# A change to a kernel

A Trainium2 kernel in raw Bass. Each change is traced through the code before it is run; then its result is given, and at the end why.

## The inputs

From the reference program:

~~~python
D_MODEL = 1024
BATCH = 1
SEQ = 1024
DEPTH = 1
N_HEADS = 8
HEAD_DIM = 64
N_KV_HEADS = 2
GROUP = N_HEADS // N_KV_HEADS
ATTN_WIDTH = N_HEADS * HEAD_DIM
KV_WIDTH = 2 * N_KV_HEADS * HEAD_DIM
N_NSA_BRANCHES = 3
CMP_BLOCK = 32
CMP_STRIDE = 16
CMP_HIDDEN = 64
SEL_BLOCK = 64
SEL_TOP_N = 16
WINDOW = 512
Q_BLOCK = 128
POOL_GROUPS = 4
POOL_GROUP_DIM = 128
POOL_WIDTH = POOL_GROUPS * POOL_GROUP_DIM
POOL_WINDOWS = (2, 4, 8, 16)
N_MIXERS = 2
D_FF = 4 * D_MODEL
IN_WIDTH = ATTN_WIDTH + N_NSA_BRANCHES * KV_WIDTH + N_NSA_BRANCHES * N_HEADS + POOL_WIDTH + N_MIXERS * D_MODEL
EPS = 1e-6
NEG = -1e30
FORCE = 1e6
kernel_name = "nsa_pool_gated_hybrid"
_drawn_inputs = setup_inputs
def setup_inputs(seed: int = 0) -> dict:
    key = jax.random.key(seed)
    ks = jax.random.split(key, 16)
    def nrm(k, shape, fan_in):
        return jax.random.normal(k, shape, jnp.float32) * (fan_in ** -0.5)
    def gain(k, shape):
        return 1.0 + 0.02 * jax.random.normal(k, shape, jnp.float32)
    return {
        "x": jax.random.normal(ks[0], (BATCH, SEQ, D_MODEL), jnp.float32),
        "norm1_g": gain(ks[1], (DEPTH, D_MODEL)),
        "w_in": nrm(ks[2], (DEPTH, D_MODEL, IN_WIDTH), D_MODEL),
        "cmp_pe": 0.02 * jax.random.normal(ks[3], (DEPTH, 2, CMP_BLOCK, HEAD_DIM), jnp.float32),
        "cmp_w1": nrm(ks[4], (DEPTH, 2, CMP_BLOCK, HEAD_DIM, CMP_HIDDEN), CMP_BLOCK * HEAD_DIM),
        "cmp_w2": nrm(ks[5], (DEPTH, 2, CMP_HIDDEN, HEAD_DIM), CMP_HIDDEN),
        "w_attn_proj": nrm(ks[6], (DEPTH, ATTN_WIDTH, D_MODEL), ATTN_WIDTH),
        "w_pool": nrm(ks[7], (DEPTH, POOL_GROUPS, POOL_GROUP_DIM, POOL_GROUP_DIM), POOL_GROUP_DIM),
        "pool_scale": gain(ks[8], (DEPTH, POOL_WIDTH)),
        "w_pool_proj": nrm(ks[9], (DEPTH, POOL_WIDTH, D_MODEL), POOL_WIDTH),
        "w_out": nrm(ks[10], (DEPTH, D_MODEL, D_MODEL), D_MODEL),
        "norm2_g": gain(ks[11], (DEPTH, D_MODEL)),
        "w_ff1": nrm(ks[12], (DEPTH, D_MODEL, D_FF), D_MODEL),
        "w_ff2": nrm(ks[13], (DEPTH, D_FF, D_MODEL), D_FF),
        "final_g": gain(ks[14], (D_MODEL,)),
    }
def setup_inputs(seed=0):
    import zlib
    import numpy as np
    out = dict(_drawn_inputs(seed))
    spreads = {}
    factors = {'norm1_g': 4.742,
     'cmp_pe': 200.0,
     'pool_scale': 18.338,
     'norm2_g': 13.312,
     'final_g': 23.653}
    for name, (base, spread) in spreads.items():
        noise = np.random.default_rng([zlib.crc32(name.encode()), seed]).standard_normal(out[name].shape)
        drawn = base * np.exp(spread * noise) if base else spread * noise
        out[name] = __import__('jax').numpy.asarray(drawn.astype(out[name].dtype))
    for name, factor in factors.items():
        out[name] = (out[name] * factor).astype(out[name].dtype)
    return out
~~~

## The kernel

This version passes the check below. Parts that the changes do not touch are left out, as marked.

~~~python
import concourse.bass as bass
from concourse import mybir
from contextlib import ExitStack
def hybrid_trunk(nc, x, norm1_g, w_in, cmp_pe, cmp_w1, cmp_w2, w_attn_proj, w_pool, pool_scale,
                 w_pool_proj, w_out, norm2_g, w_ff1, w_ff2, final_g, out):
    f32 = mybir.dt.float32
    f32r = mybir.dt.float32r
    ALU = mybir.AluOpType
    ACT = mybir.ActivationFunctionType
    P = 128
    S, D = x.shape[1], x.shape[2]
    KT = D // P
# ... lines 13 to 36 left out
    PAIRS = FF // (2 * P)
    RP = 2
    ROUNDS = PAIRS // RP
    I_B11, I_B21, I_T2, I_T1, I_T3, I_B22, I_T4, N_PROD = 0, 1, 2, 3, 4, 5, 6, 7
# ... lines 41 to 57 left out
    with ctx:
# ... lines 59 to 205 left out
        for part in range(2):
            for j in range(HK):
                for name in ("A11", "A12", "A22", "S1", "S2", "S3", "S4"):
                    if j < HK - 1 or name in ("A11", "S3"):
                        home = free_tiles.pop(0)
                    elif name in ("A12", "S1", "S2"):
# ... lines 212 to 215 left out
                    if part and name in ("S1", "S2", "S3", "S4"):
# ... lines 217 to 224 left out
        for q in range(RP):
            for c, name in enumerate(("A11", "A12", "A22", "S1", "S2", "S3", "S4")):
                for part in range(2):
                    hid[name, q, part] = at(f"h{name}_{q}_{part}", [P, HALF], hid_homes[q][2 * c + part], f32r)
                if name in ("S1", "S2", "S3", "S4"):
# ... lines 230 to 235 left out
        RING = 4
        ring_hi = [at(f"ring_hi{c}", [P, HK, P], WHI + TILE * ((2 + c) % RING), f32r) for c in range(RING)]
        ring_lo = [at(f"ring_lo{c}", [P, HK, P], WLO + TILE * ((2 + c) % RING), f32r) for c in range(RING)]
        b11, b12, b21, b22 = (raw[c][:] for c in range(4))
        source = {I_B11: b11, I_B21: b21, I_T2: t2[:], I_T1: b11, I_T3: b12, I_B22: b22, I_T4: t2[:]}
# ... lines 241 to 342 left out
        def last_done(c):
            return 2 * N5 + DONE_ROUND * (ROUNDS - 1) + RP * N_PROD + c + 1
# ... lines 345 to 352 left out
        N_LAST = item(ROUNDS - 1, RP * N_PROD)
# ... lines 354 to 357 left out
        def weights_of(g):
            if g >= N_LAST + RING:
                return last_hi[:, g - N_LAST - RING], last_lo[:, g - N_LAST - RING]
            return ring_hi[g % RING][:], ring_lo[g % RING][:]
# ... lines 362 to 365 left out
        HID_AT = {I_T2: 0, I_T3: 1, I_B22: 2, I_T4: 3}
        HID_NAME = ("A11", "A22", "A12", "S1")
        HID_LO = ("A11", "A22", "A12", "S2", "S1", "S3", "S4")
# ... lines 369 to 374 left out
        HI_ORDER = [(name, j) for j in range(HK) for name in ("A11", "S3")] + \
                   [(name, j) for j in range(HK) for name in ("A12", "A22", "S1", "S2", "S4")]
        LO_ORDER = [(name, j) for j in range(HK) for name in ("A11", "S3")] + \
                   [(name, j) for j in range(HK) for name in ("A12", "S2", "S1", "S4", "A22")]
        RAW_ORDER = [("S3", j) for j in range(HK)] + [(name, j) for j in range(HK) for name in ("S1", "S2", "S4")]
        PRODUCTS = (("A11", "X"), ("A12", "Z"), ("S2", "X"), ("S1", "Y"), ("S3", "X"), ("S4", "Y"), ("A22", "X"))
# ... lines 381 to 399 left out
        def _(sp):
# ... lines 401 to 420 left out
            def load_unit(n):
                if n < N1:
                    load(n, w_in_u[:, :, bass.ds(proj_col(n), P)], n % 2)
                elif n < N3:
# ... lines 425 to 578 left out
            def load_down(m, split):
                sp.wait_ge(w_lo, split)
                sp.dma_start(raw_dn[m % 4][:], w_ff2_u[:, HK * (ROUNDS - 1):HK * ROUNDS, m * P:(m + 1) * P]).then_inc(dn_in[m % 4], 16)
            N_SETS = SETS * (ROUNDS - 1) + RP
# ... lines 583 to 587 left out
            for n in range(1, N_SETS):
# ... lines 589 to 595 left out
                sp.wait_ge(w_lo, past + I_B22 + 1)
                load_set(n, 3)
            for m in range(KT):
                load_down(m, N5 + N_LAST - N_PROD + (I_T3, I_T3, I_T4, I_T4)[m] + 1 if m < 4 else N5 + N_LAST + m - 4 + 1)
# ... lines 600 to 605 left out
            for b in range(4):
                for e in range(2):
                    sp.wait_ge(added[b][e], 16 * QUADS * (ROUNDS - 1))
# ... lines 609 to 620 left out
        def _(pool):
# ... lines 622 to 685 left out
            for r in range(ROUNDS - 1):
# ... lines 687 to 697 left out
        def _(act):
# ... lines 699 to 891 left out
            def item_hi(g):
                n, i = divmod(g, N_PROD)
                if g < N_LAST:
                    if i in (I_B11, I_B21):
                        act.wait_ge(up_in[2 * i], 16 * (n + 1))
                    if i == I_B22:
                        act.wait_ge(up_in[3], 16 * (n + 1))
                    if i in (I_T1, I_T2, I_T3, I_T4):
                        act.wait_ge(t_ready, 4 * n + {I_T1: 1, I_T2: 2, I_T3: 3, I_T4: 4}[i])
# ... lines 901 to 905 left out
                elif g < RING:
                    act.wait_ge(u_done, 2 * N5)
                elif g < N_LAST + RING:
                    act.wait_ge(u_done, item_done(g - RING))
# ... lines 910 to 912 left out
            def op_high(name, j):
                dst = ops[name, j, 0][:]
                if name in ("S1", "S2", "S4"):
                    act.wait_ge(op_raw, RAW_ORDER.index((name, j)) + 1)
                    nc.scalar.activation(dst, raws[name, j][:], ACT.Copy).then_inc(op_hi, 1)
                elif name == "S3":
                    act.wait_ge(op_raw, RAW_ORDER.index((name, j)) + 1)
                    nc.scalar.activation(dst, raws[name, j][:], ACT.Copy, scale=g2[:, j:j + 1]).then_inc(op_hi, 1)
                else:
                    m, h = {"A11": (j, 0), "A12": (j + HK, 0), "A22": (j + HK, 1)}[name]
                    act.wait_ge(res[h], m + 1)
                    nc.scalar.activation(dst, xT[:, m, h * HALF:(h + 1) * HALF], ACT.Copy, scale=g2[:, m:m + 1]).then_inc(op_hi, 1)
            def pre_product(j):
                nc.scalar.activation(raws["S1", j][:], xT[:, j, HALF:], ACT.Copy, scale=g2[:, j:j + 1]).then_inc(pre_ready, 1)
            COPY_AT = {0: (0, "X"), I_T2: (1, "X"), I_T1: (2, "Y"), I_T4: (3, "X")}
            def copy_up(p, i):
                r, q = divmod(p, RP)
                b, which = COPY_AT[i]
                act.wait_ge(u_done, up_done(p, i))
                if r:
                    act.wait_ge(added[b][q], 16 * QUADS * r)
                nc.scalar.activation(sums[b][q][:], up_bank(p, which), ACT.Copy).then_inc(copied, 1)
            def square_x(m, h):
                act.wait_ge(sq_sum, 2 * m + h)
                nc.scalar.activation(sqt[:], xT[:, m, h * HALF:(h + 1) * HALF], ACT.Square).then_inc(sq_ready, 1)
            for m in range(KT):
                n = N4 + m
                if m < KT - 1:
                    split_hi(n + 1, (n + 1) % 2, raw_need(n + 1))
                else:
                    item_hi(0)
                    item_hi(1)
                j = m % HK
                if m < HK:
                    op_high("A11", j)
                    act.wait_ge(res[1], m + 1)
                    if j < HK - 1:
                        pre_product(j)
                    op_high("S3", j)
                else:
                    op_high("A12", j)
                    if j == HK - 1:
                        pre_product(j)
                    square_x(m, 0)
                    op_high("A22", j)
                    if j == HK - 1:
                        item_hi(2)
                    for name in ("S1", "S2"):
                        op_high(name, j)
                    if j == HK - 1:
                        item_hi(3)
                        copy_up(0, 0)
                    op_high("S4", j)
                    square_x(m, 1)
            def copy_down(r, d, i, e):
                b, which = COPY_AT[i]
                act.wait_ge(u_done, down_done(r, d, i, e))
                if d:
                    act.wait_ge(added[b][e], 16 * (QUADS * r + d))
                else:
                    act.wait_ge(hid_sum, 4 * (RP * r + e + 1))
                    act.wait_ge(hid_lo, hid_counts(RP * r + e)[0] + 3)
                nc.scalar.activation(sums[b][e][:], down_bank(r, d, which, e), ACT.Copy).then_inc(copied, 1)
            def hidden_hi(p, c):
                t = sums[SUM_TILE[c]][p % RP][:]
                act.wait_ge(relued, 4 * p + c + 1)
                nc.scalar.activation(t, t, ACT.Square).then_inc(squared, 1)
                if c < 3 or p >= PAIRS - RP:
                    if p == 1 and c == 0:
                        act.wait_ge(st_res, 16 * HALVES)
                    act.wait_ge(squared, 4 * p + c + 1)
                    nc.scalar.activation(hid[HID_NAME[c], p % RP, 0][:], t, ACT.Copy).then_inc(hid_hi, 1)
            def hidden_sums_hi(p, names):
                for name in names:
                    act.wait_ge(hid_sum, 4 * p + ("S1", "S2", "S4", "S3").index(name) + 1)
                    nc.scalar.activation(hid[name, p % RP, 0][:], hid_raw[name, p % RP][:], ACT.Copy).then_inc(hid_hi, 1)
            def root2_of():
                for h in range(2):
                    act.wait_ge(ms_done, 2)
                    nc.scalar.activation(inv2[:, h * HALF:(h + 1) * HALF], psU[:, 2 + h], ACT.Sqrt, scale=1.0 / D, bias=epsb[:]).then_inc(root2, 1)
            for r in range(ROUNDS):
                for k in range(SETS if r < ROUNDS - 1 else RP):
                    p, d = RP * r + k, k - RP
                    for i in range(N_PROD):
                        g = item(r, N_PROD * k + i)
                        tail = i == 0 and 1 <= k <= RP and r < ROUNDS - 1
# ... lines 999 to 1010 stand in the diff
                        if p == 0 and i == I_T2:
# ... lines 1012 to 1018 stand in the diff
                cols = slice(h * HALF, (h + 1) * HALF)
                act.wait_ge(res[h], KT + m + 1)
                if m and (i - 2) % KT and i >= 2:
                    act.wait_ge(fin_add, (i - 2) - (i - 2) // KT)
                nc.scalar.activation(sqf[:, i % 2] if m else sqs[:, h], xF[:, m, cols], ACT.Square).then_inc(fin_sq, 1)
                act.wait_ge(fin_sq, i + 1)
                if i < HALVES - 1:
                    nc.scalar.activation(xF[:, m, cols], xF[:, m, cols], ACT.Copy, scale=gf[:, m:m + 1]).then_inc(fin_x, 1)
            def root_f(h):
                act.wait_ge(fin_ss, h + 1)
                nc.scalar.activation(msq[:, 4 * h:4 * h + 4], sum_bank(h), ACT.Sqrt, scale=1.0 / D, bias=epsb[:]).then_inc(fin_rms, 1)
            def result(t):
                act.wait_ge(fin_r, t // 4 + 1)
                act.wait_ge(fin_t, TURNS.index(t) + 1)
                if t >= 4:
                    act.wait_ge(st_out[t % 4], 32)
                for c in range(2):
                    nc.scalar.activation(ost[:, t % 4, c * HALF:(c + 1) * HALF], fin_half(t, c), ACT.Copy,
                                         scale=msq[:, t:t + 1]).then_inc(fin_o[1], 1)
            for m in range(RING, KT):
                item_hi(N_LAST + m)
            for i in range(HALVES):
                square_f(i)
                if i == KT + 1:
                    root_f(0)
                if i in (KT + 3, KT + 5):
                    result(i - KT - 2)
            root_f(1)
            for t in (5, 7):
                result(t)
        @block.vector
        def _(dve):
            count = [0]
            def link(ins):
                count[0] += 1
                ins.then_inc(chain_v, 1)
                dve.wait_ge(chain_v, count[0])
            def split_lo(n, slot):
                dve.wait_ge(w_hi, n + 1)
                nc.vector.tensor_tensor(wlo[:, slot], wraw[:, slot], whi[:, slot].bitcast(f32), ALU.subtract).then_inc(w_lo, 1)
            def split_lo_gate(n, slot):
                dve.wait_ge(w_hi, n + 1)
                nc.vector.tensor_tensor(whi[:, slot, :, 32:32 + NG], wraw[:, slot, :, 0:NG], whi[:, slot, :, 0:NG].bitcast(f32),
                                        ALU.subtract).then_inc(w_lo, 1)
            def normalize(t):
                dve.wait_ge(rms_ready, t + 1)
                nc.vector.reciprocal(msq[:, t:t + 1], msq[:, t:t + 1]).then_inc(rstd_ready, 1)
                dve.wait_ge(rstd_ready, t + 1)
                xs = xt[:, t, :].rearrange("p (h n) -> p h n", h=2)
                nc.vector.scalar_tensor_tensor(out=xs, in0=xs, scalar=msq[:, t:t + 1], in1=g1b,
                                               op0=ALU.mult, op1=ALU.mult).then_inc(xs_ready, 1)
            def h_low(t):
                for q in range(2):
                    dve.wait_ge(h_hi, 2 * t + q + 1)
                    last = nc.vector.tensor_tensor(alo[:, 4 * q:4 * q + 4, t * P:(t + 1) * P],
                                                   turn_bank(t, q).rearrange("p (k t) -> p k t", k=4),
                                                   ahi[:, 4 * q:4 * q + 4, t * P:(t + 1) * P].bitcast(f32), ALU.subtract)
                last.then_inc(h_lo, 1)
            dve.wait_ge(consts, 2)
            dve.wait_ge(g1_ps, 1)
            for t in range(3):
                normalize(t)
            h_low(0)
            normalize(3)
            h_low(1)
            h_low(2)
            split_lo(0, 0)
            h_low(3)
            normalize(4)
            normalize(5)
            split_lo(1, 1)
            h_low(4)
            normalize(6)
            h_low(5)
            normalize(7)
            h_low(6)
            dve.wait_ge(gain_t, 1)
            nc.vector.tensor_copy(gcol[:], psU[:, 3, 0:GAINS]).then_inc(gain_ready, 1)
            h_low(7)
            def evac_proj(n, slot, col, reuse=None):
# ... lines 1099 to 1165 left out
            for n in range(N1):
                if n + 1 == U_GATE:
                    split_lo_gate(n + 1, (n + 1) % 2)
                elif n:
# ... lines 1170 to 1351 left out
            def combine(g):
                n, i = divmod(g, N_PROD)
                if g >= N_LAST or i > I_T1:
                    return
                if i == 0:
                    dve.wait_ge(up_in[1], 16 * (n + 1))
                    nc.vector.tensor_tensor(b11, b12, b11, ALU.subtract).then_inc(t_ready, 1)
                elif i == 1:
                    dve.wait_ge(t_ready, 4 * n + 1)
                    dve.wait_ge(up_in[3], 16 * (n + 1))
                    nc.vector.tensor_tensor(t2[:], b11, b22, ALU.subtract).then_inc(t_ready, 1)
                elif i == 2:
                    nc.vector.tensor_tensor(b12, b22, b12, ALU.subtract).then_inc(t_ready, 1)
                else:
                    dve.wait_ge(t_ready, 4 * n + 2)
                    nc.vector.tensor_tensor(t2[:], b21, t2[:], ALU.add).then_inc(t_ready, 1)
            def op_rawly(name, j):
                m = j + HK
                dst = raws[name, j][:]
                if name == "S3":
                    nc.vector.tensor_tensor(dst, xT[:, j, 0:HALF], xT[:, j, HALF:], ALU.subtract).then_inc(op_raw, 1)
                    return
                if name == "S1":
                    dve.wait_ge(pre_ready, j + 1)
                    src, other, col, op1 = xT[:, m, HALF:], dst, m, ALU.add
                elif name == "S2":
                    dve.wait_ge(op_raw, RAW_ORDER.index(("S1", j)) + 1)
                    src, other, col, op1 = xT[:, j, 0:HALF], raws["S1", j][:], j, ALU.subtract
                else:
                    dve.wait_ge(op_raw, RAW_ORDER.index(("S2", j)) + 1)
                    src, other, col, op1 = xT[:, m, 0:HALF], raws["S2", j][:], m, ALU.add
                nc.vector.scalar_tensor_tensor(out=dst, in0=src, scalar=g2[:, col:col + 1], in1=other,
                                               op0=ALU.mult, op1=op1).then_inc(op_raw, 1)
            def op_low(name, j):
                dve.wait_ge(op_hi, HI_ORDER.index((name, j)) + 1)
                hi, lo = ops[name, j, 0][:].bitcast(f32), ops[name, j, 1][:]
                if name in ("S1", "S2", "S4"):
                    nc.vector.tensor_tensor(lo, raws[name, j][:], hi, ALU.subtract).then_inc(op_lo, 1)
                    return
                if name == "S3":
# ... lines 1392 to 1408 left out
            for m in range(KT):
# ... lines 1410 to 1412 left out
                else:
                    item_lo(0)
                    combine(0)
# ... lines 1416 to 1421 left out
                if m < HK:
                    op_rawly("S3", j)
                    dve.wait_ge(op_raw, j + 1)
                    op_low("S3", j)
                    continue
                if j == HK - 1:
                    combine(1)
                op_rawly("S1", j)
                op_rawly("S2", j)
                if j == HK - 1:
                    item_lo(2)
                    combine(2)
                op_rawly("S4", j)
                op_low("S2", j)
                if j == HK - 1:
                    item_lo(3)
                    combine(3)
                op_low("S1", j)
                op_low("S4", j)
                op_low("A22", j)
                add_square(m, 1)
            def norm2_factor(h):
                cols = slice(h * HALF, (h + 1) * HALF)
                dve.wait_ge(root2, h + 1)
                nc.vector.reciprocal(inv2[:, cols], inv2[:, cols]).then_inc(inv_ready, 1)
            SUM_BANK = ("Z", "X", "Y", "X")
            def add_up(p, i):
                c = SUM_AT[i]
                t = sums[SUM_TILE[c]][p % RP][:]
                dve.wait_ge(copied, copied_up(p, (0, 2, 1)[c]))
                dve.wait_ge(u_done, up_done(p, i))
                nc.vector.tensor_tensor(t, up_bank(p, SUM_BANK[c]), t, ALU.add).then_inc(summed, 1)
            def relu(p, c):
                r, q = divmod(p, RP)
                t = sums[SUM_TILE[c]][q][:]
                if not p:
                    dve.wait_ge(inv_ready, 1 + c % 2)
                if c == 3:
                    dve.wait_ge(u_done, up_done(p, I_T4))
                    if r:
                        dve.wait_ge(added[3][q], 16 * QUADS * r)
                    src = up_bank(p, "X")
                else:
                    dve.wait_ge(summed, summed_up(p, c))
                    src = t
                nc.vector.scalar_tensor_tensor(out=t, in0=src, scalar=0.0, in1=inv2[:, tokens(c)], op0=ALU.max,
                                               op1=ALU.mult).then_inc(relued, 1)
            def hidden_lo(p, c):
                name = HID_NAME[c]
                done = hid_counts(p)[0] + c + 1
                dve.wait_ge(hid_hi, done)
                nc.vector.tensor_tensor(hid[name, p % RP, 1][:], sums[SUM_TILE[c]][p % RP][:],
                                        hid[name, p % RP, 0][:].bitcast(f32), ALU.subtract).then_inc(hid_lo, 1)
            def hidden_sums(p, names):
                q = p % RP
                a11, a12, a22, a21 = (sums[b][q][:] for b in range(4))
                s1, s2, s3, s4 = (hid_raw[name, q][:] for name in ("S1", "S2", "S3", "S4"))
                for name in names:
                    if name == "S1":
                        dve.wait_ge(squared, 4 * p + 4)
                        nc.vector.tensor_tensor(s1, a21, a22, ALU.add).then_inc(hid_sum, 1)
                    elif name == "S2":
                        dve.wait_ge(hid_sum, 4 * p + 1)
                        nc.vector.tensor_tensor(s2, a11, s1, ALU.subtract).then_inc(hid_sum, 1)
                    elif name == "S3":
                        nc.vector.tensor_tensor(s3, a11, a21, ALU.subtract).then_inc(hid_sum, 1)
                    else:
                        dve.wait_ge(hid_sum, 4 * p + 2)
                        nc.vector.tensor_tensor(s4, a12, s2, ALU.add).then_inc(hid_sum, 1)
            def hidden_sums_lo(p, names):
                q = p % RP
                for name in names:
                    dve.wait_ge(hid_hi, hid_count(p, name))
                    nc.vector.tensor_tensor(hid[name, q, 1][:], hid_raw[name, q][:], hid[name, q, 0][:].bitcast(f32),
                                            ALU.subtract).then_inc(hid_lo, 1)
            def add_down(r, d, i, e):
                c = SUM_AT[i]
                t = sums[SUM_TILE[c]][e][:]
                dve.wait_ge(copied, copied_down(r, d, (0, 2, 1)[c], e))
                dve.wait_ge(u_done, down_done(r, d, i, e))
                nc.vector.tensor_tensor(t, down_bank(r, d, SUM_BANK[c], e), t, ALU.add).then_inc(summed, 1)
            for r in range(ROUNDS):
                for k in range(SETS if r < ROUNDS - 1 else RP):
                    p, d = RP * r + k, k - RP
                    for i in range(N_PROD):
                        g = item(r, N_PROD * k + i)
# ... lines 1508 to 1515 stand in the diff
                        if k < RP and i in SUM_AT:
                            if i != I_T4:
                                add_up(p, i)
                            if p == 0 and i == I_T3:
                                relu(p, 0)
                            if p or i != I_B21:
                                relu(p, SUM_AT[i])
                        if k < RP and i == I_T4:
                            hidden_lo(p, 2)
                        if k >= RP and i in SUM_AT and i != I_T4:
                            for e in range(2):
# ... lines 1527 to 1533 stand in the diff
                        if tail:
                            hidden_sums_lo(p - 1, ("S3", "S4"))
                        if p == 0 and i in (I_T2, I_T1):
                            norm2_factor(i == I_T1)
                        if k < RP and i == (I_T2 if p else I_T3):
                            hidden_lo(p, 0)
                        if k < RP and i == I_T3:
                            hidden_lo(p, 1)
                        if k < RP and i == I_T4 and r == ROUNDS - 1:
                            hidden_lo(p, 3)
            def add_square_f(i):
                h, m = divmod(i, KT)
                if m:
                    dve.wait_ge(fin_sq, i + 1)
                    if m > 1:
                        dve.wait_ge(fin_add, i - h - 1)
                    nc.vector.tensor_tensor(sqs[:, h], sqs[:, h], sqf[:, i % 2], ALU.add).then_inc(fin_add, 1)
            def inverse_f(h):
                dve.wait_ge(fin_rms, h + 1)
                nc.vector.reciprocal(msq[:, 4 * h:4 * h + 4], msq[:, 4 * h:4 * h + 4]).then_inc(fin_r, 1)
                dve.wait_ge(fin_r, h + 1)
            def result(t):
                dve.wait_ge(fin_t, TURNS.index(t) + 1)
                if t >= 4:
                    dve.wait_ge(st_out[t % 4], 32)
                for c in range(2):
                    nc.vector.tensor_scalar(ost[:, t % 4, c * HALF:(c + 1) * HALF], fin_half(t, c), msq[:, t:t + 1], None,
                                            ALU.mult).then_inc(fin_o[0], 1)
            for m in range(RING, KT):
                item_lo(N_LAST + m)
            for i in range(HALVES):
                m, h = i % KT, i // KT
                cols = slice(h * HALF, (h + 1) * HALF)
                if i == HALVES - 1:
                    add_square_f(i - 1)
                dve.wait_ge(ld_res[i % 4], 16 * (i // 4 + 1))
                dve.wait_ge(u_done, last_done(i))
                nc.vector.tensor_tensor(xF[:, m, cols], psU[:, i % 4], xF[:, m, cols], ALU.add).then_inc(res[h], 1)
                if 0 < i < HALVES - 1:
                    add_square_f(i - 1)
                if i == KT + 2:
                    inverse_f(0)
                if i in (KT + 3, KT + 5):
                    result(i - KT - 3)
            dve.wait_ge(res[1], 2 * KT)
            dve.wait_ge(fin_add, 2 * (KT - 1) - 1)
            nc.vector.tensor_scalar(sqf[:, 0], xF[:, KT - 1, HALF:], gf[:, KT - 1:KT], None, ALU.mult).then_inc(fin_last, 1)
            inverse_f(1)
            for t in (4, 6):
                result(t)
        @block.tensor
        def _(pe):
            def three(ps, slot, k, w, hi, lo, cols, start, stop):
                nc.tensor.matmul(ps, whi[:, slot, w], hi[:, k, cols], start=start, stop=False)
                nc.tensor.matmul(ps, whi[:, slot, w], lo[:, k, cols], start=False, stop=False)
                return nc.tensor.matmul(ps, wlo[:, slot, w], hi[:, k, cols], start=False, stop=stop)
            def unit(n, slot, hi, lo, bank, before):
                pe.wait_ge(w_lo, n + 1)
                for h in range(2):
                    part(h, 0, KT, slot, hi, lo, bank, before)
            def part(h, k0, k1, slot, hi, lo, bank, before=None):
                for k in range(k0, k1):
                    if before:
                        before(h, k)
                    last = three(psU[:, bank + h], slot, k, k, hi, lo, slice(h * HALF, (h + 1) * HALF), k == 0, k == KT - 1)
                if k1 == KT:
                    last.then_inc(u_done, 1)
            pe.wait_ge(consts, 1)
            def keep_clock(n):
                for _ in range(n):
                    nc.tensor.matmul(psU[:, 0, 0:P], ident[:], ones[:], start=True, stop=True)
            keep_clock(1)
            pe.wait_ge(g1_in, 16)
            for h in range(2):
                last = nc.tensor.matmul(psU[:, 2 + h], ones[0:1, :], g1row[:, h * HALF:(h + 1) * HALF], start=True, stop=True)
            last.then_inc(g1_ps, 1)
            def turn_x(t):
                pe.wait_ge(xs_ready, t + 1)
                if t >= 2:
                    pe.wait_ge(h_lo, t - 1)
# ... lines 1614 to 1710 left out
            for n in range(N1):
# ... lines 1712 to 1714 left out
                elif n == U_GATE:
# ... lines 1716 to 1897 left out
            def up_product(p, i):
# ... lines 1899 to 1906 left out
                elif i == 0:
                    pe.wait_ge(copied, copied_down(r - 1, 0, 3, q))
                elif i == I_B21 and r:
                    pe.wait_ge(summed, summed_down(r - 1, 1, 0, q))
                elif i == I_T2:
                    pe.wait_ge(copied, copied_up(p, 0))
                elif i == I_T1 and r:
                    pe.wait_ge(summed, summed_down(r - 1, 1, 2, q))
                elif i == I_T3:
                    pe.wait_ge(copied, copied_up(p, 1))
                elif i == I_B22:
                    pe.wait_ge(copied, copied_up(p, 2))
                elif i == I_T4:
                    pe.wait_ge(summed, summed_up(p, 1))
                first, more = i in (0, I_B21, I_T1), i in (I_T2, I_T3, I_B22, I_T4)
# ... lines 1922 to 1929 left out
            def down_product(r, d, i, e):
# ... lines 1931 to 1938 left out
                elif i == 0 and r:
                    pe.wait_ge(copied, copied_down(r - 1, 1, 3, e))
                elif i == 0:
                    pe.wait_ge(root2, 2)
                elif i == I_B21:
                    pe.wait_ge(summed, summed_down(r, 0, 0, e) if d else summed_up(RP * r + e, 0))
                elif i == I_T2:
                    pe.wait_ge(copied, copied_down(r, d, 0, e))
                elif i == I_T1:
                    pe.wait_ge(summed, summed_down(r, 0, 2, e) if d else summed_up(RP * r + e, 2))
                elif i == I_T3:
                    pe.wait_ge(copied, copied_down(r, d, 1, e))
                elif i == I_B22:
# ... lines 1952 to 1954 left out
                first, more = i in (0, I_B21, I_T1), i in (I_T2, I_T3, I_B22, I_T4)
# ... lines 1956 to 1964 left out
            def down_part(g, h, ps, first):
                hi, lo = weights_of(g)
                for k in range(HK):
                    q, t = divmod(k, 2)
                    name = (("A11", "A12"), ("S1", "A22"))[h][t]
                    if first:
                        pe.wait_ge(hid_lo, hid_count(RP * (ROUNDS - 1) + q, name))
# ... lines 1972 to 1980 left out
            for r in range(ROUNDS):
# ... lines 1982 to 1986 left out
                if r == ROUNDS - 1:
# ... lines 1988 to 1992 left out
            def last_turn(t, k0, k1):
                h = t // 4
                for k in range(k0, k1):
                    if t == 1 and k == 0:
                        pe.wait_ge(fin_rms, 1)
                    elif 2 <= t < 6 and k == 0:
                        pe.wait_ge(fin_o[t % 2], 2 * (t // 2))
                    elif t == 7 and k % 4 == 0:
                        pe.wait_ge(res[1], KT + 7 + k // 4)
                    elif t == 6 and k == 4:
                        pe.wait_ge(res[1], KT + 6)
                    elif t == 6 and k == 0:
# ... lines 2005 to 2029 left out
            for i in range(HALVES):
# ... lines 2031 to 2033 left out
                if i < 2:
                    pe.wait_ge(copied, copied_down(ROUNDS - 2, 1, 3, i))
                elif i < 4:
# ... lines 2037 to 2078 left out
~~~

## The check

Each version is built for the chip and then run in the instruction-level simulator with its race detector on. The run must end, and the outputs must be finite and agree with the reference within bounds. A version can fail by a data race, a semaphore race, a deadlock, NaN or inf, wrong values, a read of memory that it has not written, or a refusal by the build. The simulator fills memory that was never written with NaN and refuses most reads of bytes that still belong to an earlier tile. The race detector takes semaphore waits and drains, with what follows from them, as order. Queue order serves between TensorE's matmuls and transposes, except in the row-tile case below; on another engine it does not order a compute instruction's write after an earlier compute instruction's read, whatever the distance. It also counts as data races, when nothing orders them, two engines on one PSUM bank and 32-partition quadrant, reads included; two matmuls from different row tiles of one tiling mode into one bank and quadrant; and two Pool instructions in which different Q7 cores both read or both write the same 16 partitions, the cores being counted from each operand's start partition. A wait on an engine's compute instruction covers its earlier compute instructions. Most reads of SBUF or PSUM bytes last written under another tensor's name are refused, padding included.

## Change 1, to the kernel above

~~~diff
--- before.py
+++ after.py
@@ -999,12 +999,16 @@
                         if k < RP and i in (0, I_T2, I_T1) and p + i:
                             copy_up(p, i)
                         if tail and k == RP:
+                            copy_down(r, d, i, 0)
                             hidden_sums_hi(p - 1, ("S2", "S1"))
-                        if k >= RP and i in COPY_AT:
+                            copy_down(r, d, i, 1)
+                            hidden_sums_hi(p - 1, ("S3", "S4"))
+                        elif k >= RP and i in COPY_AT:
                             for e in range(2):
                                 copy_down(r, d, i, e)
-                        if tail and k == RP:
-                            hidden_sums_hi(p - 1, ("S3", "S4"))
+                        last = k == RP - 1 and i == I_T4 and r < ROUNDS - 1
+                        if last:
+                            hidden_hi(p, HID_AT[i])
                         item_hi(g + RING)
                         if tail and k < RP:
                             hidden_sums_hi(p - 1, ("S2", "S1", "S3", "S4"))
@@ -1012,7 +1016,7 @@
                             root2_of()
                         if p == 0 and i == I_T3:
                             hidden_hi(p, 0)
-                        if k < RP and i in HID_AT and p + HID_AT[i]:
+                        if k < RP and i in HID_AT and p + HID_AT[i] and not last:
                             hidden_hi(p, HID_AT[i])
             def square_f(i):
                 h, m = divmod(i, KT)
@@ -1508,8 +1512,10 @@
                         tail = i == 0 and 1 <= k <= RP and r < ROUNDS - 1
                         if tail and k == RP:
                             hidden_sums(p - 1, ("S1", "S2", "S4"))
-                            hidden_sums_lo(p - 1, ("S2", "S1"))
+                            hidden_sums_lo(p - 1, ("S2",))
                             hidden_sums(p - 1, ("S3",))
+                            hidden_sums_lo(p - 1, ("S1",))
+                            combine(g - 2 + RING)
                         if tail:
                             item_lo(g - 1 + RING)
                             combine(g - 1 + RING)
@@ -1527,7 +1533,8 @@
                                 add_down(r, d, i, e)
                         if k >= RP or i != I_T4 or r == ROUNDS - 1:
                             item_lo(g + RING)
-                            combine(g + RING)
+                            if k != RP - 1 or i != I_B22 or r == ROUNDS - 1:
+                                combine(g + RING)
                         if tail and k < RP:
                             hidden_sums(p - 1, ("S1", "S2", "S4", "S3"))
                             hidden_sums_lo(p - 1, ("S2", "S1"))
~~~

### Trace

1. The diff, hunk by hunk.
 - ACT, tail with k == RP: `copy_down(r, d, i, 0)` now precedes the S2/S1 high parts, e = 1 follows them, then S3/S4. This touches sums[0][e], the down X bank, `copied`, `hid_hi`. The general `copy_down` loop becomes `elif`.
 - ACT, `last` (k = RP-1, T4, not the last round): `hidden_hi(p, 3)` moves ahead of `item_hi(g + RING)`. It touches one sums tile, `relued`, `squared`.
 - ACT, the later `hidden_hi` is skipped when `last`.
 - DVE tail: the S1 low part goes after the S3 sum, and `combine(g - 2 + RING)` is added. It touches hid, hid_raw, `hid_lo`, `hid_sum`, raw b12, `t_ready`.
 - DVE: `combine(g + RING)` is skipped at k = RP-1, i = I_B22, outside the last round.

2. Is each combine still issued exactly once and in order? FF = 4096, so PAIRS = 16, ROUNDS = 8, RP = 2. In a non-last round at k = 1, i = 5, the offset is 12, and the skipped item is 16 = 7·2 + 2, that is combine number 2 of set k = 2. At k = 2, i = 0 the offset is 14, and `combine(g - 2 + RING)` is again item 16. `combine(g - 1 + RING)` is item 17, number 3. The T4 step at k = 1 issues no combine, by `if k >= RP or i != I_T4 or r == ROUNDS - 1`. At k = 0, i = 5 the guard keeps the old call. The last round (r = 7) also keeps it, where `g >= N_LAST` returns anyway. The `t_ready` sequence 4n+1 to 4n+4 is unchanged.

3. Does anything read b12 between the old and new places of that combine? It runs `nc.vector.tensor_tensor(b12, b22, b12, ALU.subtract)`. The earlier reader is combine 0, and combine 1 waits `t_ready, 4 * n + 1`, which covers that read. The only item sourced from the new b12 is T3 (item 4). Its high half is `item_hi(g + RING)` at k = 2, i = 0, waiting `t_ready` 4n+3. T1 (item 3) is split at k = 1, T4, and needs only 4n+1. The reload of b22 waits `w_lo, past + I_B22 + 1`, and the item 5 low part comes later on DVE than the moved combine. No reader arrives early.

4. t2 is the harder case: item_lo of T2 (item 16) reads t2 on DVE, and combine 3 writes t2. Queue order does not cover a DVE write after a read, and `dve.wait_ge(t_ready, 4 * n + 2)` reaches only combine 1. Does some wait lie between? At the tail, `hidden_sums` runs S1 and then `dve.wait_ge(hid_sum, 4 * p + 1)`. S1 is issued after that item_lo, so waiting for S1 covers the read. That wait still stands ahead of combine 3. The ACT read of t2 is covered because item_lo works from the high half; its body is left out.

5. Can the early `copy_down(r, 0, 0, 0)` block for ever? It waits for `down_done(r, 0, 0, 0)`, `hid_sum >= 4 * (RP * r + 1)` and `hid_lo` at base + 3 for pair RP·r. In round 0 that is hid_sum 4, reached at the k = 1 tail when S1, S2, S4, S3 of pair 0 were formed. Product 0 is taken as ("A11", "X") from `PRODUCTS`, so it needs A11 of both pairs; `hidden_lo(p, 0)` ran at I_T2 of pair 1. Its weights, offset 14, were split at offset 10 (k = 1, i = 3). None of this stands behind S2 or S1 of pair 1. The first lines of `down_product` are left out; the printed branches ask for `copied_down(r - 1, 1, 3, e)` or `root2`, both earlier on ACT.

6. Can e = 1 block? It needs `hid_sum >= 4 * (RP * r + 2)`, all four sums of pair p-1. DVE makes S1, S2, S4, then waits for the S2 high part, then makes S3. ACT issues the S2 and S1 high parts before the e = 1 copy, and each needs only hid_sum 4(p-1)+2 at most. S3 therefore is reached. The new order needs S2's high part alone before S3, so the cycle does not form. DVE then waits for S1's high part, already issued, and reaches combine 2. ACT finishes the copy, S3, S4 and meets `item_hi` of T3, whose combine does not wait on S3 or S4 high parts. The chain closes.

7. Do the counted semaphores still match? `hid_hi` order remains S2, S1, S3, S4, matching `HID_LO`; `hid_lo` also remains S2, S1, then S3, S4 after `if tail: hidden_sums_lo(p - 1, ("S3", "S4"))`. `hid_sum` order is S1, S2, S4, S3, as `hidden_sums_hi` indexes it. `copied` sees e = 0 and then e = 1 with nothing between. Since i = 0 lies in `COPY_AT`, the `elif` loses no copy and doubles none; k = 2, i = 2, 3, 6 and k = 3 still take it.

8. Does the e = 0 copy overwrite sums[0][0] under a reader? Readers of pair RP·r's A11 are S2, S3 (hid_sum 4), `hidden_lo` c = 0 (within hid_lo base + 3), and ACT's own Square and Copy. The last are covered since `hidden_lo` waited `hid_hi`. S2/S1 of p-1 use q = 1 tiles, so their high parts do not protect this tile and their later place costs nothing. For e = 1 the same waits cover tile sums[0][1], S3's read of a11 included. On the PSUM side, ACT reads only after u_done.

9. `hidden_hi(p, 3)` earlier: it waits `relued, 4 * p + 4`. `relu(p, 3)` on DVE waits for up product T4, `added`, and previous work; before it at B22 is item_lo of item 16, whose high part ACT already issued. Nothing there wants `item_hi(g + RING)` of item 17. That item itself waits on product g, which is the same T4 product. For p ≤ 13 the branch `c < 3 or p >= PAIRS - RP` is false, so only Square runs, and `squared` reaches 4p+4 in its old order. `last` is assigned in every pass before use; the second call is suppressed only in that pass.

10. Does S1's low part after S3 collide? It reads hid_raw S1 and hid S1 high, and writes hid S1 low; S3 writes hid_raw S3. Separate names and hid homes are printed, while the hid_raw addresses are left out. DVE low parts wait on `hid_hi`, so the RAW on the high half is ordered. Both inputs are SBUF tensors of the same shape as before, and no operand or dtype is new.

11. Weighing: the change is a reordering in which skipped and added calls pair up exactly, counters keep their order, and the wait graph at the tail has no printed cycle. The riskiest access is the earlier ACT write of sums[0][0], closed by `act.wait_ge(hid_sum, 4 * (RP * r + e + 1))` with the hid_lo wait. The remaining doubt is a deadlock through unseen waits of `down_product`. The forecast is a pass.

Verdict before the run: it passes the check (chance of passing: 88 in 100).

### Result

The version passed the check. It also gave the right result on a Trainium2 chip.

## Why change 1 passed

A near version deadlocked:

~~~text
DeadlockException: Deadlock detected!
simulate(): machine quiescent with 32 timeline(s) still parked — deadlock:
  core 0 I-1267: parked on SemWait { wait: SyncWait { sync_type: semaphore, id: 212, ant_name: Some("summed"), wait_mode: sem_ge_imm, wait_value: Some(7), wait_reg: None }, receive_overhead_ns: 8 }
  core 0 I-12866: parked on SemWait { wait: SyncWait { sync_type: semaphore, id: 221, ant_name: Some("hid_lo"), wait_mode: sem_ge_imm, wait_value: Some(11), wait_reg: None }, receive_overhead_ns: 29 }
[cut]
~~~

From that version to this one:

~~~diff
--- before.py
+++ after.py
@@ -1000,7 +1000,8 @@
                             copy_up(p, i)
                         if tail and k == RP:
-                            for e in range(2):
-                                copy_down(r, d, i, e)
-                            hidden_sums_hi(p - 1, ("S2", "S1", "S3", "S4"))
+                            copy_down(r, d, i, 0)
+                            hidden_sums_hi(p - 1, ("S2", "S1"))
+                            copy_down(r, d, i, 1)
+                            hidden_sums_hi(p - 1, ("S3", "S4"))
                         elif k >= RP and i in COPY_AT:
                             for e in range(2):
@@ -1513,7 +1514,7 @@
                             hidden_sums(p - 1, ("S1", "S2", "S4"))
                             hidden_sums_lo(p - 1, ("S2",))
+                            hidden_sums(p - 1, ("S3",))
+                            hidden_sums_lo(p - 1, ("S1",))
                             combine(g - 2 + RING)
-                            hidden_sums_lo(p - 1, ("S1",))
-                            hidden_sums(p - 1, ("S3",))
                         if tail:
                             item_lo(g - 1 + RING)
~~~

It could most easily have broken at the set tail, where ACT and DVE feed each other. `copy_down(r, d, i, 1)` waits `act.wait_ge(hid_sum, 4 * (RP * r + e + 1))`. With e = 1 that needs all four sums of pair p-1, S3 being the last. DVE forms S3 just after `hidden_sums_lo(p - 1, ("S2",))`, which waits `hid_hi` for S2. ACT issues that S2 high part in `hidden_sums_hi(p - 1, ("S2", "S1"))` ahead of the e = 1 copy, and it needs only the second sum. Nothing closes a circle.

The near version ran both copies before every high part, and formed S3 after the S2 and S1 low parts. ACT waits for S3, DVE for S2's high part, which stands behind ACT's copy: a cycle, fixed by the code's waits and the in-order queues.

The message names `hid_lo` at 11. Pair 0 adds 3 + 4 = 7 and pair 1 three more, so 11 is S2's low part of pair 1, the one DVE could not make. The waiter is likely TensorE's S2 product. `summed` at 7 follows the six up-sums of pairs 0 and 1, so it likely waits for the first down-sum, behind the stuck DVE. The message names neither engine.

The trace in hindsight. The forecast was right. Step 6 decided it: it put the S2 high part before the e = 1 copy and showed that S3 is reached, which rules out the very cycle the near version has. Recounted: the moved combine is item 16 = 12 + 4 = 14 - 2 + 4, and the e = 1 wait is 4 * (p - 1) + 4. Step 5 leaned on the left-out start of `down_product`, step 4 on the left-out body of `item_lo`, and step 10 on left-out hid_raw addresses. The simulator run settles the deadlock doubt and shows no race in these places; the chip run gave the right result.

To carry over. When a copy that waits on a sum counter moves ahead of high parts on one queue, check that the other engine can form the last counted sum without any high part queued behind that copy.
